# A change to a kernel

A Trainium2 kernel in raw Bass. Each change is traced through the code before it is run; then its result is given, and at the end why.

## The inputs

From the reference program:

~~~python
D_MODEL = 1024
BATCH = 1
SEQ = 256
DEPTH = 2
N_MIXERS = 2
N_POOL_LAYERS = (DEPTH + 1) // 2
N_DN_LAYERS = DEPTH // 2
RMS_EPS = 1e-6
POOL_WINDOWS = (2, 4, 8, 16)
POOL_GROUPS = len(POOL_WINDOWS)
POOL_GROUP_DIM = D_MODEL // POOL_GROUPS
DN_HEAD_DIM = 128
DN_HEADS = D_MODEL // DN_HEAD_DIM
DN_KEY_DIM = DN_HEADS * DN_HEAD_DIM
DN_CONV = 4
DN_CHUNK = 64
DN_IN_DIM = 4 * DN_KEY_DIM + 2 * DN_HEADS
DENSE_FF = 2816
N_EXPERTS = 8
TOP_K = 2
EXPERT_FF = 3584
DEPTH_2 = 1
MEM_LEN = 256
HD = 64
SB_HEADS = 8
FOX_HEADS = 8
MEM_HEADS = 4
MEM_HD = 128
D_SB = SB_HEADS * HD
D_FOX = FOX_HEADS * HD
D_MEM = MEM_HEADS * MEM_HD
N_BRANCH = 3
D_FF = 4 * D_MODEL
BLOCK_Q = 128
EPS = 1e-6
NEG_INF = -1e30
SPLITS = (D_SB, D_SB, D_SB, D_FOX, D_FOX, D_FOX, FOX_HEADS, D_MEM, N_BRANCH * D_MODEL)
D_IN = sum(SPLITS)
_drawn_inputs = setup_inputs
def setup_inputs(seed=0):
    out = dict(first_inputs(seed))
    for name, value in second_inputs(seed + 1).items():
        if name != "x":
            out[name + "_2"] = value
    return out
def setup_inputs(seed=0):
    import zlib
    import numpy as np
    out = dict(_drawn_inputs(seed))
    spreads = {}
    factors = {'g_mix_norm_2': 5.423,
     'g_mem_norm_2': 8.0,
     'g_fox_q_2': 8.0,
     'g_fox_k_2': 8.0,
     'g_mem_q_2': 8.0,
     'g_mem_k_2': 8.0,
     'g_mlp_norm_2': 9.36}
    for name, (base, spread) in spreads.items():
        noise = np.random.default_rng([zlib.crc32(name.encode()), seed]).standard_normal(out[name].shape)
        drawn = base * np.exp(spread * noise) if base else spread * noise
        out[name] = __import__('jax').numpy.asarray(drawn.astype(out[name].dtype))
    for name, factor in factors.items():
        out[name] = (out[name] * factor).astype(out[name].dtype)
    return out
~~~

## The kernel

This version passes the check below. Parts that the changes do not touch are left out, as marked.

~~~python
from contextlib import ExitStack
import numpy as np
import concourse.bass as bass
from concourse import mybir
F32 = mybir.dt.float32
FR = mybir.dt.float32r
I32 = mybir.dt.int32
ALU = mybir.AluOpType
ACT = mybir.ActivationFunctionType
AX = mybir.AxisListType.X
P = 128
D = 1024
S = 256
NT = S // P
KD = D // P
CB = 512
KC = 4
EPS = 1e-6
# ... lines 19 to 82 left out
    def block(name, w, c0, n, rows, k0=0, first_sizes=()):
# ... lines 84 to 101 left out
    for hf, (f0, blocks) in enumerate(FF_HALVES):
# ... lines 103 to 129 left out
    for hf in range(2):
# ... lines 131 to 139 left out
def build(nc, t, out):
    with ExitStack() as ctx:
        def sb(name, shape, dt=F32):
            return ctx.enter_context(nc.sbuf_tensor(name, shape, dt))
        def sem(name):
            return ctx.enter_context(nc.semaphore(name))
# ... lines 146 to 158 left out
        small = sb("small", [P, 336])
# ... lines 160 to 163 left out
        def at(name, shape, off, dt=F32):
            return nc.alloc_sbuf_tensor_at(name, shape, dt, offset=area + int(off * 1024))
        hid1 = at("hid1", [P, 16, S], 0, FR)
        hid2 = at("hid2", [P, 16, S], 16, FR)
# ... lines 168 to 203 left out
        mem_sq = at("mem_sq", [P, D], 0)
        h_sq = at("h_sq", [P, D], 16)
# ... lines 206 to 223 left out
        hs = small[:, 144:208].rearrange("p (a b) -> p a b", a=4)
        st = small[:, 208:272].rearrange("p (a b) -> p a b", a=16)
        dnv = small[:, 80:336].rearrange("p (a b) -> p a b", a=16)
        (V_BETA, V_X, V_M, V_E, V_G, V_GC, V_GL, V_EGC, V_EKD, V_SS, _, V_R, _, V_TMP, _, V_EA) = range(16)
# ... lines 228 to 236 left out
        NORMS = ("n0", "n1", "n2", "n3", "mm", "fin", "m2", "m3")
        def cells(tag, j):
            c = 8 * NORMS.index(tag) + 2 * j
            return small[:, c:c + 2]
# ... lines 241 to 245 left out
        for _, _, _, kc, n in pieces:
            stream.append((t["tiles"][_at:_at + P * kc * n].rearrange("(p x) -> p x", p=P), kc, n))
            _at += P * kc * n
        HEADED = {"mk": (k_memT, 128, "mem_k"), "sbq": (q_sbT, 0, None), "sbk": (k_sbT, 0, None),
                  "fxq": (q_foxT, 64, "fox_q"), "fxk": (k_foxT, 64, "fox_k"), "mq": (q_memT, 128, "mem_q")}
        KEPT = {"mv": v_mem, "sbv": v_sb, "fxv": v_fox}
        NORMED = [n for n in ("mk", "fxq", "fxk", "mq")]
# ... lines 253 to 256 left out
        WIDTH = {"sb": SB_HD, "fx": SB_HD, "mm": MEM_HD}
        QUERY_TILES = {"fx": (slice(0, P), slice(P, 3 * P)), "mm": (slice(0, S), slice(S, 2 * S))}
        O_OF = {"sb": o_sb, "fx": o_fox, "mm": o_mem}
# ... lines 260 to 273 left out
        tp_free = {"A": sem("tp_free_act"), "D": sem("tp_free_dve")}
        acc_free = {"A": sem("acc_free_act"), "D": sem("acc_free_dve")}
# ... lines 276 to 288 stand in the diff
        route_act = sem("route_act")
        route_dve = sem("route_dve")
        items_ready = sem("items_ready")
# ... lines 292 to 304 left out
        moe_done = sem("moe_done")
        mem_loaded = sem("mem_loaded")
# ... lines 307 to 312 stand in the diff
        sb_l = sem("sb_l")
        sb_sp = sem("sb_sp")
# ... lines 315 to 321 left out
        small_act = sem("small_act")
        small_dve = sem("small_dve")
# ... lines 324 to 331 left out
        rs_ready = sem("rs_ready")
        block = ctx.enter_context(nc.Block())
# ... lines 334 to 344 left out
        def _(pe):
# ... lines 346 to 353 left out
            def result(name):
                _, _, owner, n = batch_of[name]
                pe.wait_ge(tp_free[owner], n)
# ... lines 357 to 363 left out
            def tile(name, j, a1, a2, turned=None, ready=None, mid=None):
                banks, n, tiles = group_of[name][0], cbs[name][2], tiles_of[name]
                i, kc = tiles[j], stream[tiles[j]][1]
                k0 = sum(stream[q][1] for q in tiles[:j])
                assert i == len(tiles_done)
                tiles_done.append(i)
                s = i % SPL
                pe.wait_ge(split_hi, i + 1)
                if turned:
                    result((turned, (k0 + kc - 1) // 2))
                if ready:
                    ready(k0 + kc - 1)
                for tt in range(NT):
                    for k in range(kc):
                        ch = k0 + k
                        b1 = w_hi[:, s, k * n:k * n + n]
                        o = banks[tt][:, 0:n]
                        x1 = a1[:, ch, tt * P:tt * P + P]
                        x2 = a2[:, ch, tt * P:tt * P + P]
                        nc.tensor.matmul(o, x1, b1, start=j == 0 and k == 0, stop=False)
                        nc.tensor.matmul(o, x2, b1, start=False, stop=False)
                    if mid and tt == 0:
                        mid()
                pe.wait_ge(split_lo, i + 1)
                for tt in range(NT):
                    for k in range(kc):
                        b2 = w_lo[:, s, k * n:k * n + n]
                        x1 = a1[:, k0 + k, tt * P:tt * P + P]
                        last = nc.tensor.matmul(banks[tt][:, 0:n], x1, b2, start=False,
                                                stop=j == len(tiles) - 1 and k == kc - 1)
                last.then_inc(used, 1)
# ... lines 395 to 453 left out
            def deltanet():
# ... lines 455 to 474 left out
                for c in range(1, 8):
# ... lines 476 to 486 left out
                    if c == 2:
                        pe.wait_ge(small_dve, 2)
# ... lines 489 to 498 left out
                    if c == 7:
                        pe.wait_ge(rs_ready, 1)
# ... lines 501 to 593 left out
                nc.tensor.matmul(b[:, 0:8], C("before"), sel[0], start=True, stop=True)
                nc.tensor.matmul(b[:, 8:16], C("ones"), sel[0], start=True, stop=False)
                nc.tensor.matmul(b[:, 8:16], C("before"), sel[1], start=False, stop=True)
# ... lines 597 to 701 left out
            def second_block():
                def turn_heads(name):
                    if HEADED[name][1]:
                        pe.wait_ge(h_scaled, NORMED.index(name) + 1)
# ... lines 706 to 807 left out
                for br, (o, done) in enumerate(((o_sb, ("out", HEADS2.index(("sb", 7)))), (o_fox, ("out", HEADS2.index(("fx", 7)))),
                                                 (o_mem, ("out", HEADS2.index(("mm", 3)))))):
                    result(done)
                    for j in range(2):
                        b = tp_bank(("oT", br, j), "D")
                        for k in range(2):
                            for tt in range(NT):
                                ch = 2 * j + k
# ... lines 816 to 833 left out
                tile(out1, 1, xT1, xT2, mid=lambda: turn_norm("m3", h, (0,), (acc_free["D"], added(out0))))
                for hf in range(2):
                    def turn(b):
                        pe.wait_ge(relu_sq, 2 * (4 * hf + b + 1))
                        for tt in range(NT):
                            bk = tp_bank((("fhid", hf, b), tt), "D")
# ... lines 840 to 842 left out
                    if hf == 0:
                        up0, up1 = ("f_up", 0, 0), ("f_up", 0, 1)
                        begin(up0, "A")
                        tile(up0, 0, xT1, xT2, turned="m3")
                        turn_norm("m3", h, (1,), (acc_free["D"], 0, added(out1)))
                        begin(up1, "A")
                        tile(up1, 0, xT1, xT2)
                        tile(up0, 1, xT1, xT2, turned="m3")
                        tile(up1, 1, xT1, xT2)
                        turn(0)
                    for b in range(0 if hf else 2, 4):
# ... lines 854 to 866 stand in the diff
                for j in range(2):
                    ch = 2 * g + j
                    nc.tensor.matmul(b[:, j * S:j * S + S], pool_u[:, 0, ch * P:ch * P + P], pool_m[:, 0, g, :],
                                     start=True, stop=False)
                    last = nc.tensor.matmul(b[:, j * S + P:j * S + S], pool_u[:, 1, ch * P:ch * P + P],
                                            pool_m[:, 1, g, P:S], start=False, stop=True)
                last.then_inc(tp_done, 1)
            def pool_out(c):
# ... lines 875 to 880 left out
                result(("pool", 2 * c + 1))
                s = i % SPL
                for tt in range(NT):
                    for w in range(2):
                        for k in range(2):
                            ch = 4 * c + 2 * w + k
# ... lines 887 to 894 left out
            gemm(("pool_in", 0), "A", xT1, xT2, ready=lambda ch: pe.wait_ge(x_split, ch + 1))
# ... lines 896 to 910 left out
            tile(gate0, 0, xT1, xT2, turned="n1")
# ... lines 912 to 914 left out
            tile(gate0, 1, xT1, xT2, turned="n1")
            tile(up0, 1, xT1, xT2)
            for hf, (f0, blocks) in enumerate(FF_HALVES):
# ... lines 918 to 926 left out
                down0, down1 = ("down", hf, 0), ("down", hf, 1)
# ... lines 928 to 941 left out
        def _(sp):
            def load(tiles):
                for i in tiles:
# ... lines 945 to 947 left out
                    sp.dma_start(raw[:, i % RAW, 0:kc * n], src).then_inc(landed[i % RAW], 16)
# ... lines 949 to 961 left out
            sp.dma_start(row[:], t["rows"].broadcast_to((P, N_ROW))).then_inc(setup, 16)
# ... lines 963 to 972 left out
            sp.wait_ge(items_ready, 1)
            last = sp.value_load(item_i[0:1, 13:14], min_val=NE - 1, max_val=MAX_ITEMS - 1)
            def load_item(i, end):
                now = sp.value_load(item_i[0:1, bass.ds(i, 1)], min_val=0, max_val=NE - 1)
                after = sp.value_load(item_i[0:1, bass.ds(i + 1, 1)], min_val=0, max_val=NE - 1)
                for j in range(RAW, end):
# ... lines 979 to 981 left out
                    sp.wait_ge(items_ready, 1)
# ... lines 983 to 994 left out
        def _(act):
            act.wait_ge(first_in, 16)
            told = {}
            state = {"split": 0, "limit": NA, "own": 0, "hi": 0}
            def tell(ins, signal):
                told[signal] = told.get(signal, 0) + 1
                ins.then_inc(signal, 1)
                act.wait_ge(signal, told[signal])
            def own(ins):
                tell(ins, a_own)
            def split_to(n):
                n = min(n, state["limit"])
                for i in range(state["split"], n):
                    _, kc, w = stream[i]
# ... lines 1009 to 1019 left out
            def batch(name):
                b, n, _, _ = batch_of[name]
# ... lines 1022 to 1025 left out
                act.wait_ge(acc_free["D"], group_of[name][3])
            def norm_squares(tag, src, squares_to=None):
# ... lines 1028 to 1040 stand in the diff
                for p in [2 * half + q for half in halves for q in range(2)]:
                    b = batch((tag, p))
# ... lines 1043 to 1046 left out
                    for j in range(2):
                        tell(nc.scalar.activation(xT1[:, 2 * p + j, :], b[:, j * S:j * S + S], ACT.Copy,
                                                  scale=G(gain, step * (2 * p + j))), hi_out)
            def transition(tag, gain, end, complete):
                split_to(end + 1)
                norm_turn(tag, gain, halves=(0,))
                split_to(end + 3)
                complete()
# ... lines 1055 to 1061 stand in the diff
            def keep(name, dst):
                tell(nc.scalar.activation(dst, batch(name)[:, :].rearrange("p (a b) -> p a b", a=4), ACT.Copy),
                     tp_free["A"])
            def deltanet():
                def conv(c):
                    for j in range(2):
                        b = batch(("conv", c, j))
                        for k in range(2):
                            ch = 4 * c + 2 * j + k
                            tell(nc.scalar.activation(qkvT[ch // 8][:, ch % 8, :], b[:, k * S:k * S + S], ACT.Copy,
                                                      scale=G("conv", 4 * ch + 3)), hi_out)
                    for j in range(2):
                        result(("conv", c, j))
                        ch = 4 * c + 2 * j
                        x = qkvT[ch // 8][:, ch % 8:ch % 8 + 2, :]
                        tell(nc.scalar.activation(x, x, ACT.Silu), silu_done)
                for c in range(8):
                    banks = after(("dn_in", c))
                    if c < 6:
# ... lines 1081 to 1084 left out
                        norm_used("n2")
                        for tt in range(NT):
                            tell(nc.scalar.activation(xn[:, c % 2, tt * CB:tt * CB + CB], banks[tt][:, :], ACT.Copy,
                                                      scale=root("n2", tt)), acc_free["A"] if tt else a_own)
                    else:
                        for tt in range(NT):
                            tell(nc.scalar.activation(z_s[:, tt, (c - 6) * CB:(c - 5) * CB], banks[tt][:, :], ACT.Silu,
                                                      scale=root("n2", tt)), acc_free["A"] if tt else a_own)
                    if c == 1:
                        result("ba")
                        own(nc.scalar.activation(dnv[:, V_BETA, :], dnv[:, V_BETA, :], ACT.Exp, scale=-1.0))
                        own(nc.scalar.activation(dnv[:, V_EA, 0:8], R("alog"), ACT.Exp))
                        act.wait_ge(small_dve, 1)
                        own(nc.scalar.activation(dnv[:, V_E, :], dnv[:, V_E, :], ACT.Exp))
                        tell(nc.scalar.activation(dnv[:, V_E, :], dnv[:, V_E, :], ACT.Ln, bias=1.0), small_act)
                    if 1 <= c <= 6:
                        conv(c - 1)
                    if c == 4:
                        for m in range(2):
# ... lines 1104 to 1113 stand in the diff
                    for tt in range(NT):
                        for hg in range(2):
                            keep((n, tt, hg), dst[:, tt, 4 * hg:4 * hg + 4, :])
                for tt in range(NT):
                    for hg in range(2):
                        act.wait_ge(dec_min, 2 * tt + hg + 1)
                        x = buf["dec", tt, hg][:, :, :]
                        tell(nc.scalar.activation(x, x, ACT.Exp), dec_exp)
# ... lines 1122 to 1127 left out
                for tt in range(NT):
                    for hg in range(2):
                        keep(("vnew", tt, hg), buf["X", tt, hg][:, :, :])
                    if tt == 0:
                        for hg in range(2):
# ... lines 1133 to 1148 stand in the diff
                    b = batch(("gather", half))
                    tell(nc.scalar.activation(xT1[:, 4 * half:4 * half + 4, 0:P],
# ... lines 1151 to 1158 left out
                    split(j, 0)
                act.wait_ge(mem_loaded, 32)
# ... lines 1161 to 1169 stand in the diff
                    def split_until(j):
                        for k in range(at_[0], j):
# ... lines 1172 to 1206 left out
                act.wait_ge(moe_done, 1)
            def second_block():
# ... lines 1209 to 1215 stand in the diff
                    norm_used(norm)
                    if name in KEPT:
                        for tt in range(NT):
                            tell(nc.scalar.activation(KEPT[name][:, tt, :], banks[tt][:, :], ACT.Copy,
                                                      scale=root(norm, tt)), acc_free["A"] if tt else a_own)
                        return
                    x = xn[:, STAGE[name], :]
                    for tt in range(NT):
                        tell(nc.scalar.activation(x[:, tt * CB:tt * CB + CB], banks[tt][:, :], ACT.Copy,
                                                  scale=root(norm, tt)), acc_free["A"] if tt else a_own)
                    if name != "mk":
                        head_roots(name)
                def head_roots(name):
                    x = xn[:, STAGE[name], :]
                    if name in NORMED:
                        q = NORMED.index(name)
                        if q:
# ... lines 1233 to 1246 stand in the diff
                    if name in HEADED and prev[c % 2]:
                        split_to(group_of["b_in", name][1] + SPL - 1)
                        result(("heads", prev[c % 2], 1))
                    if name in HEADED:
                        prev[c % 2] = name
                    if c == 1:
                        split_to(group_of["b_in", name][1] + SPL - 1)
                        act.wait_ge(fox_dve, 1)
                        own(nc.scalar.activation(fx[:, F_E, :], fx[:, F_E, :], ACT.Exp))
                        tell(nc.scalar.activation(fx[:, F_E, :], fx[:, F_E, :], ACT.Ln, bias=1.0), fox_act)
                    headed(name)
                def scores(u):
                    kind, hh = HEADS2[u]
                    x = heads_in[:, u % 8, :]
                    if kind == "sb":
                        if u >= 8:
                            result(("out", u - 8))
# ... lines 1264 to 1300 left out
                for c in range(2):
                    for br in range(3):
# ... lines 1303 to 1307 left out
                        for tt in range(NT):
                            tell(nc.scalar.activation(gate2[:, tt, :], banks[tt][:, :], ACT.Sigmoid,
                                                      scale=root("m2", tt)), acc_free["A"] if tt else a_own)
# ... lines 1311 to 1318 left out
                for hf in range(2):
# ... lines 1320 to 1324 left out
                    for b in range(4):
# ... lines 1326 to 1328 left out
                        for tt in range(NT):
                            tell(nc.scalar.activation(gate_s[:, tt, :], banks[tt][:, :], ACT.Relu,
                                                      scale=root("m3", tt)), acc_free["A"] if tt else a_own)
# ... lines 1332 to 1336 left out
            def x_high(k):
                act.wait_ge(x_in[(k >= 2) + (k >= 4)], 16)
                nc.scalar.activation(xT1[:, k, :], x_T[:, k, :], ACT.Copy, scale=G("mix0", k)).then_inc(hi_out, 1)
                told[hi_out] = told.get(hi_out, 0) + 1
            for k in range(KD):
                x_high(k)
# ... lines 1343 to 1349 stand in the diff
                for tt in range(NT):
                    tell(nc.scalar.activation(pool_u[:, tt, c * CB:c * CB + CB], banks[tt][:, :], ACT.Copy,
                                              scale=root("n0", tt)), acc_free["A"] if tt else a_own)
# ... lines 1353 to 1356 left out
            transition("n1", "ffn0", group_of["pool_out", 1][1], lambda: act.wait_ge(h_done, 4))
            norm_used("n1")
# ... lines 1359 to 1361 left out
            for hf, (f0, blocks) in enumerate(FF_HALVES):
                nb = len(blocks)
                def hidden(b):
                    for tt in range(NT):
                        bk = batch((("hid", hf, b), tt))
                        n = cbs["up", hf, b][2] // P
                        tell(nc.scalar.activation(hid1[:, 4 * b:4 * b + n, tt * P:tt * P + P],
                                                  bk[:, 0:n * P].rearrange("p (k c) -> p k c", k=n), ACT.Copy), hi_out)
                for b in range(nb):
# ... lines 1371 to 1375 left out
                    for tt in range(NT):
                        tell(nc.scalar.activation(gate_s[:, tt, 0:n], banks[tt][:, 0:n], ACT.Silu, scale=root("n1", tt)),
# ... lines 1378 to 1382 left out
            transition("n2", "mix1", group_of["down", 1, 1][1],
                       lambda: act.wait_ge(acc_free["D"], group_of["down", 1, 1][3]))
# ... lines 1385 to 1390 stand in the diff
            told = {}
            state = {"split": 0, "limit": NA, "own": 0, "hi": 0, "sq": 0, "rs": 0, "acc": 0}
            def tell(ins, signal):
                told[signal] = told.get(signal, 0) + 1
                ins.then_inc(signal, 1)
                dve.wait_ge(signal, told[signal])
            def own(ins):
                tell(ins, d_own)
            def split_to(n):
                n = min(n, state["limit"])
                for i in range(state["split"], n):
                    _, kc, w = stream[i]
# ... lines 1403 to 1410 left out
                return banks
# ... lines 1412 to 1431 stand in the diff
                    if gain is None:
# ... lines 1433 to 1444 left out
            def transition(tag, gain, end, add):
                split_to(end + 1)
                norm_turn(tag, gain, halves=(0,))
# ... lines 1448 to 1457 stand in the diff
            def batch(name):
                b, n, owner, m = batch_of[name]
                assert owner == "D" and m == told.get(tp_free["D"], 0) + 1, name
                dve.wait_ge(tp_done, n)
                return b
            def narrow_batch(name, cols):
                n = cols.stop - cols.start
                tell(nc.vector.tensor_copy(narrow_T[0:n, :], batch((name, "T"))[0:n, 0:S]), tp_free["D"])
# ... lines 1466 to 1476 stand in the diff
                def conv(c):
                    for j in range(2):
                        b = batch(("conv", c, j))
                        high(2)
                        for back in range(1, CONV):
                            for k in range(2):
                                dve.wait_ge(d_own, told[d_own] - (back > 1))
                                ch = 4 * c + 2 * j + k
                                o = qkvT[ch // 8][:, ch % 8, back:S]
                                end = k == 1 and back == CONV - 1
                                nc.vector.scalar_tensor_tensor(
                                    out=o, in0=b[:, k * S:k * S + S - back], scalar=G("conv", 4 * ch + 3 - back),
                                    in1=o, op0=ALU.mult, op1=ALU.add).then_inc(tp_free["D"] if end else d_own, 1)
                                told[tp_free["D"] if end else d_own] += 1
                        dve.wait_ge(d_own, told[d_own])
                        dve.wait_ge(tp_free["D"], told[tp_free["D"]])
                state["limit"] = cbs["dn_in", 7][1]
                for c in range(8):
                    split_to(group_of["dn_in", c][1] + SPL - 1)
                    if c == 0:
# ... lines 1497 to 1500 left out
                        tell(nc.vector.tensor_tensor(wide(V_BETA), ba[:, :, 0, :], roots, ALU.mult), tp_free["D"])
# ... lines 1502 to 1505 left out
                        dve.wait_ge(small_act, 1)
# ... lines 1507 to 1509 left out
                        tell(nc.vector.scalar_tensor_tensor(out=wide(V_G), in0=wide(V_M), scalar=-1.0,
                                                            in1=dnv[:, V_EA, 0:8].unsqueeze(1).broadcast_to((P, NT, 8)),
                                                            op0=ALU.mult, op1=ALU.mult), small_dve)
                    if c == 6:
                        b = batch("ssq")
                        tell(nc.vector.tensor_scalar(dnv[:, V_SS:V_SS + 2, :].rearrange("p m (t h) -> p m t h", t=NT),
                                                     b[:, 0:32].rearrange("p (t m h) -> p m t h", t=NT, m=2),
                                                     EPS, None, ALU.add), tp_free["D"])
                        tell(nc.vector.memset(small[:, 70:71], 0.0), small_dve)
                    if 1 <= c <= 6:
                        conv(c - 1)
                    if c == 2:
                        b = batch("gc")
                        own(nc.vector.tensor_copy(dnv[:, V_GC:V_GC + 2, :], b[:, 0:32].rearrange("p (a b) -> p a b", a=2)))
                        tell(nc.vector.tensor_tensor(dnv[:, V_EKD, :], b[:, 16:32], dnv[:, V_GC, :], ALU.subtract),
                             tp_free["D"])
                        tell(nc.vector.memset(small[:, 70:71], 0.0), small_dve)
                    if c == 5:
# ... lines 1528 to 1544 stand in the diff
                    return m.unsqueeze(1).broadcast_to((P, 4, P))
                def level(l, tt, hg):
# ... lines 1547 to 1580 left out
                for tt in range(NT):
# ... lines 1582 to 1599 left out
                    for hg in range(2):
                        o = xn[:, tt, hg * CB:hg * CB + CB].rearrange("p (a b) -> p a b", a=4)
                        if tt:
                            tell(nc.vector.tensor_tensor(o, bank4(("o", tt, hg)), o, ALU.add), tp_free["D"])
                        else:
                            tell(nc.vector.tensor_copy(o, bank4(("o", tt, hg))), tp_free["D"])
                        tell(nc.vector.memset(small[:, 70:71], 0.0), o_done)
                state["limit"] = NA
# ... lines 1608 to 1615 stand in the diff
                        (P, HEADS, P)), ALU.mult), xn_done)
                split_to(cbs["dn_in", 7][1] + 1)
# ... lines 1618 to 1620 left out
            def experts():
                norm_turn("n3", "ffn1")
                dve.wait_ge(gain_in, 16)
# ... lines 1624 to 1630 stand in the diff
                     tp_free["D"])
                own(nc.vector.tensor_tensor(lg, lg, R("router_b").unsqueeze(1).broadcast_to((P, NT, NE)), ALU.add))
                jlt = C("jlt").rearrange("p (a b) -> p a b", a=NE)
                jlt2 = jlt.unsqueeze(1).broadcast_to((P, NT, NE, NE))
                big, tie = (rt[:, q:q + NT * NE, :].rearrange("p (t a) b -> p t a b", t=NT) for q in (R_BIG, R_TIE))
                other = lg.unsqueeze(2).broadcast_to((P, NT, NE, NE))
                this = lg.unsqueeze(3).broadcast_to((P, NT, NE, NE))
# ... lines 1638 to 1640 left out
                own(nc.vector.tensor_tensor(big, big, tie, ALU.add))
                own(nc.vector.tensor_reduce(rt[:, R_RANK:R_RANK + 2, :], big, AX, ALU.add))
# ... lines 1643 to 1645 left out
                tell(nc.vector.tensor_tensor(rt[:, R_EXP:R_EXP + 2, :], lg,
                                             rt[:, R_MAX, 0:2].unsqueeze(2).broadcast_to((P, NT, NE)), ALU.subtract),
# ... lines 1648 to 1688 left out
                for q, table in ((R_BIG, item_pos), (R_TIE, item_gate)):
                    x = rt[:, q:q + NT * more, :].rearrange("p (t r) e -> p t r e", t=NT)
                    own(nc.vector.tensor_tensor(x, table[:, :, 0:NE].unsqueeze(2).broadcast_to((P, NT, more, NE)),
                                                ind.unsqueeze(1).broadcast_to((P, NT, more, NE)), ALU.mult))
                    own(nc.vector.tensor_reduce(table[:, :, NE:NE + more], x, AX, ALU.add))
                own(nc.vector.tensor_scalar(item_pos[:, :, NE:NE + more], item_pos[:, :, NE:NE + more], float(P), None,
# ... lines 1695 to 1705 left out
                def split(j, i):
                    dve.wait_ge(m_hi, i * MT + (j + 1))
                    nc.vector.tensor_tensor(w_lo[:, j % SPL, :], raw[:, j % RAW, :], w_hi[:, j % SPL, :],
# ... lines 1709 to 1715 stand in the diff
                    reads = [0]
                    def split_until(j):
# ... lines 1718 to 1720 left out
                    def read(ins):
                        reads[0] += 1
                        ins.then_inc(m_read, 1)
# ... lines 1724 to 1735 left out
                    for f in range(FB):
# ... lines 1737 to 1748 left out
                        if f == FB - 2:
                            picks = [0]
                            def done(ins):
                                picks[0] += 1
                                ins.then_inc(m_pick, 1)
# ... lines 1754 to 1767 left out
                for tt in range(NT):
                    dve.wait_ge(m_tp, n * M_BANKS + (tt + 1))
                    hh = h[:, tt, CB:D]
                    ins = nc.vector.tensor_tensor(hh, tp[tt][:, :], hh, ALU.add)
                    if tt:
                        tell(ins, moe_done)
                    else:
                        own(ins)
            def second_block():
# ... lines 1777 to 1783 stand in the diff
                def headed(name):
                    dst, size, gain = HEADED[name]
                    if size:
                        q = NORMED.index(name)
                        n = NT * CB // size
                        dve.wait_ge(h_square, 2 * (q + 1))
                        own(nc.vector.tensor_reduce(hs[:, 0, 0:n], head_sq[:, :, :].rearrange(
                            "p t (a b) -> p (t a) b", b=size), AX, ALU.add))
# ... lines 1792 to 1800 stand in the diff
                def turned(name):
                    dst, size, gain = HEADED[name]
                    for j in range(2):
                        b = batch(("heads", name, j))[:, :].rearrange("p (a b) -> p a b", a=2)
                        o = dst[:, 2 * j:2 * j + 2, :]
                        tell(nc.vector.tensor_scalar(o, b, G(gain), None, ALU.mult) if size
# ... lines 1807 to 1813 stand in the diff
                    split_to(group_of["b_in", name][1] + SPL - 1)
                    if c == 2:
                        b = batch("cumf")
                        tell(nc.vector.tensor_copy(fx[:, F_CUM, :], b[:, 0:16]), tp_free["D"])
                    if c == 0:
                        turned("mk")
                    elif B_IN[c - 1][0] in HEADED:
                        turned(B_IN[c - 1][0])
                    if c == 1:
                        wide = lambda v: fx[:, v, :].rearrange("p (t h) -> p t h", t=NT)
                        b = narrow_batch("forget", FORGET)
                        tell(nc.vector.tensor_tensor(wide(F_NLF), b[:, 0:16].rearrange("p (t h) -> p t h", t=NT),
                                                     cells("m2", 2).unsqueeze(2).broadcast_to((P, NT, 8)), ALU.mult),
                             tp_free["D"])
                        own(nc.vector.tensor_tensor(wide(F_NLF), wide(F_NLF),
                                                    R("forget").unsqueeze(1).broadcast_to((P, NT, 8)), ALU.add))
# ... lines 1830 to 1852 left out
                        tell(nc.vector.tensor_copy(x[:, 0:2 * S], b[:, :]), tp_free["D"])
# ... lines 1854 to 1927 left out
                for hf in range(2):
# ... lines 1929 to 1946 left out
                    for c in range(2):
                        add_to_h(("f_down", hf, c), c)
                        if hf:
                            tell(nc.vector.memset(small[:, 70:71], 0.0), out_done)
            def add_to_h(name, c):
                banks = after(name)
                for tt in range(NT):
                    hh = h[:, tt, c * CB:c * CB + CB]
                    tell(nc.vector.tensor_tensor(hh, banks[tt][:, :], hh, ALU.add), acc_free["D"] if tt else d_own)
# ... lines 1956 to 1960 left out
            for k in range(KD):
# ... lines 1962 to 1968 stand in the diff
                tell(nc.vector.tensor_tensor(mix2[:, 2 * g:2 * g + 2, :], b[:, :].rearrange("p (a b) -> p a b", a=2),
                                             mix1[:, 2 * g:2 * g + 2, :].bitcast(F32), ALU.subtract), tp_free["D"])
            def pool_add(c):
                banks, end = group_of["pool_out", c][:2]
                dve.wait_ge(used, end)
                for tt in range(NT):
                    tell(nc.vector.tensor_tensor(pool_t[:, tt, :], banks[tt][:, :], R("scale")[:, c * CB:c * CB + CB],
                                                 ALU.mult), acc_free["D"] if tt else d_own)
                for tt in range(NT):
                    hh = h[:, tt, c * CB:c * CB + CB]
                    tell(nc.vector.tensor_tensor(hh, hh, pool_t[:, tt, :], ALU.add), h_done)
# ... lines 1980 to 2065 left out
~~~

## The check

Each version is built for the chip and then run in the instruction-level simulator with its race detector on. The run must end, and the outputs must be finite and agree with the reference within bounds. A version can fail by a data race, a semaphore race, a deadlock, NaN or inf, wrong values, a read of memory that it has not written, or a refusal by the build. The simulator fills memory that was never written with NaN and refuses most reads of bytes that still belong to an earlier tile.

## Change 1, to the kernel above

~~~diff
--- before.py
+++ after.py
@@ -276,13 +276,11 @@
         a_own = sem("a_own")
         d_own = sem("d_own")
         sq_done = sem("sq_done")
-        rs_done = sem("rs_done")
         xn_done = sem("xn_done")
         norm_ready = sem("norm_ready")
         hi_out = sem("hi_out")
         out_done = sem("out_done")
         out_sent = sem("out_sent")
-        v_done = sem("v_done")
         h_done = sem("h_done")
         silu_done = sem("silu_done")
         gain_in = sem("gain_in")
@@ -307,6 +305,7 @@
         h_square = sem("h_square")
         h_sq_v = sem("h_sq_v")
         h_rs = sem("h_rs")
+        p_own = sem("p_own")
         h_scaled = sem("h_scaled")
         fox_dve = sem("fox_dve")
         fox_act = sem("fox_act")
@@ -854,13 +853,12 @@
                         gemm(("f_up", hf, b), "A", xT1, xT2)
                         if b:
                             turn(b - 1)
-                    result((("fhid", hf, 2), 1))
                     down0 = ("f_down", hf, 0)
                     begin(down0, "D")
                     for j in range(4):
                         if j == 2:
                             turn(3)
-                        tile(down0, j, hid1, hid2, ready=(lambda ch: result((("fhid", hf, 3), 1))) if j == 3 else None)
+                        tile(down0, j, hid1, hid2, ready=lambda ch: result((("fhid", hf, ch // 4), 1)))
                     gemm(("f_down", hf, 1), "D", hid1, hid2)
             def mix(g):
                 b = tp_bank(("pool", g), "D")
@@ -1028,13 +1026,6 @@
                 for tt in range(NT):
                     tell(nc.scalar.activation(xn[:, tt, :] if squares_to is None else squares_to, src[:, tt, :], ACT.Square,
                                               accum_out=cells(tag, 0)[:, tt:tt + 1]), sq_done)
-            def norm_power(tag):
-                act.wait_ge(v_done, NORMS.index(tag) + 1)
-                own(nc.scalar.activation(cells(tag, 2), cells(tag, 1), ACT.Ln))
-                tell(nc.scalar.activation(cells(tag, 2), cells(tag, 2), ACT.Exp, scale=-0.5), rs_done)
-            def norm_root(tag, src, squares_to=None):
-                norm_squares(tag, src, squares_to)
-                norm_power(tag)
             def norm_used(tag):
                 act.wait_ge(norm_ready, NORMS.index(tag) + 1)
             def norm_turn(tag, gain, step=1, halves=(0, 1)):
@@ -1055,7 +1046,6 @@
                 norm_squares(tag, h)
                 norm_turn(tag, gain, halves=(1,))
                 split_to(end + 4)
-                norm_power(tag)
             def result(name):
                 _, _, owner, n = batch_of[name]
                 act.wait_ge(tp_free[owner], n)
@@ -1104,10 +1094,7 @@
                             tell(nc.scalar.activation(squares[:, 8 * m:8 * m + 8, :], qkvT[m][:, :, :], ACT.Square),
                                  o_squared)
                     if c == 6:
-                        act.wait_ge(small_dve, 4)
-                        own(nc.scalar.activation(dnv[:, V_R:V_R + 2, :], dnv[:, V_SS:V_SS + 2, :], ACT.Ln))
-                        tell(nc.scalar.activation(dnv[:, V_R:V_R + 2, :], dnv[:, V_R:V_R + 2, :], ACT.Exp, scale=-0.5),
-                             small_act)
+                        act.wait_ge(small_dve, 3)
                         own(nc.scalar.activation(dnv[:, V_EGC, :], dnv[:, V_GC, :], ACT.Exp))
                         tell(nc.scalar.activation(dnv[:, V_EKD, :], dnv[:, V_EKD, :], ACT.Exp), small_act)
                 for n, dst in (("vn", vn), ("kn", kn)):
@@ -1133,16 +1120,13 @@
                             keep(("state", 0, hg), memory_s[:, 4 * hg:4 * hg + 4, :])
                     act.wait_ge(o_done, 2 * tt + 2)
                     tell(nc.scalar.activation(o_sq[tt][:, :], xn[:, tt, :], ACT.Square), o_squared)
-                act.wait_ge(small_dve, 5)
-                own(nc.scalar.activation(dnv[:, V_R, :], dnv[:, V_SS, :], ACT.Ln))
-                tell(nc.scalar.activation(dnv[:, V_R, :], dnv[:, V_R, :], ACT.Exp, scale=-0.5), small_act)
                 norm_turn("o", "dn_norm", 0)
             def experts():
                 act.dma_start(R("scale"), t["rows2"].broadcast_to((P, D))).then_inc(gain_in, 16)
                 split_to(group_of[("dn_out", 1)][1] + SPL)
                 norm_turn("n3", "ffn1")
                 whole(("dn_out", 1))
-                norm_root("n3", h, mem_sq[:, :])
+                norm_squares("n3", h, mem_sq[:, :])
                 act.wait_ge(route_dve, 2)
                 tell(nc.scalar.activation(rt[:, R_EXP:R_EXP + 2, :], rt[:, R_EXP:R_EXP + 2, :], ACT.Exp), route_act)
                 for half in range(2):
@@ -1161,9 +1145,7 @@
                 for tt in range(NT):
                     tell(nc.scalar.activation(mem_sq[:, :].rearrange("p (k c) -> p k c", k=KD), mem_in[tt], ACT.Square,
                                               accum_out=cells("mm", 0)[:, tt:tt + 1]), sq_done)
-                act.wait_ge(v_done, NORMS.index("mm") + 1)
-                own(nc.scalar.activation(cells("mm", 2), cells("mm", 1), ACT.Ln))
-                tell(nc.scalar.activation(cells("mm", 2), cells("mm", 2), ACT.Exp, scale=-0.5), rs_done)
+                act.wait_ge(items_ready, 1)
                 n = n_items(act)
                 with act.Fori(0, n) as i:
                     at_ = [SPL]
@@ -1209,7 +1191,7 @@
                 state["limit"] = len(stream)
                 norm_turn("mm", "mem2")
                 split_to(NA + SPL)
-                norm_root("fin", h)
+                norm_squares("fin", h)
                 def headed(name):
                     banks = after(("b_in", name))
                     norm = "mm" if name in ("mk", "mv") else "m2"
@@ -1233,14 +1215,10 @@
                             act.wait_ge(h_sq_v, q)
                         for tt in range(NT):
                             tell(nc.scalar.activation(head_sq[:, tt, :], x[:, tt * CB:tt * CB + CB], ACT.Square), h_square)
-                        act.wait_ge(h_sq_v, q + 1)
-                        n = NT * CB // HEADED[name][1]
-                        own(nc.scalar.activation(hs[:, 1, 0:n], hs[:, 0, 0:n], ACT.Ln))
-                        tell(nc.scalar.activation(hs[:, 1, 0:n], hs[:, 1, 0:n], ACT.Exp, scale=-0.5), h_rs)
                 headed("mk")
                 headed("mv")
                 norm_turn("m2", "mix2")
-                norm_root("m2", h, h_sq[:, :])
+                norm_squares("m2", h, h_sq[:, :])
                 head_roots("mk")
                 prev = {0: None, 1: "mk"}
                 for c, (name, _) in enumerate(B_IN):
@@ -1343,7 +1321,7 @@
                 split_to({0: 1, 1: 2, 3: 3, 7: 4}.get(k, 0))
             split_to(cbs["pool_in", 1][1])
             act.wait_ge(h_in, 16)
-            norm_root("n0", h)
+            norm_squares("n0", h)
             norm_used("n0")
             for c in range(2):
                 banks = after(("pool_in", c))
@@ -1385,6 +1363,49 @@
             deltanet()
             experts()
             second_block()
+        @block.gpsimd
+        def _(pool):
+            told = {}
+            def tell(ins, signal):
+                told[signal] = told.get(signal, 0) + 1
+                ins.then_inc(signal, 1)
+                pool.wait_ge(signal, told[signal])
+            def own(ins):
+                tell(ins, p_own)
+            def like(v):
+                x = small[:, 72:73]
+                return x.broadcast_to(v.shape) if len(v.shape) == 2 else x.unsqueeze(1).broadcast_to(v.shape)
+            def inverse_root(y, v, u):
+                own(nc.gpsimd.tensor_tensor(y, v, like(v), ALU.pow))
+                own(nc.gpsimd.tensor_tensor(u, y, y, ALU.mult))
+                own(nc.gpsimd.tensor_tensor(u, u, v, ALU.mult))
+                own(nc.gpsimd.tensor_scalar(u, u, -0.5, 1.5, ALU.mult, ALU.add))
+                return nc.gpsimd.tensor_tensor(y, y, u, ALU.mult)
+            def norm_root(tag):
+                ss, v, y, u = (cells(tag, j) for j in range(4))
+                pool.wait_ge(sq_done, 2 * (NORMS.index(tag) + 1))
+                own(nc.gpsimd.tensor_scalar(v, ss, 1.0 / D, EPS, ALU.mult, ALU.add))
+                tell(inverse_root(y, v, u), norm_ready)
+            own(nc.gpsimd.memset(small[:, 72:73], -0.5))
+            for tag in ("n0", "n1", "n2"):
+                norm_root(tag)
+            pool.wait_ge(small_dve, 4)
+            own(inverse_root(dnv[:, V_R:V_R + 2, :], dnv[:, V_SS:V_SS + 2, :], dnv[:, V_TMP:V_TMP + 2, :]))
+            tell(nc.gpsimd.tensor_scalar(dnv[:, V_R, :], dnv[:, V_R, :], float(P) ** -0.5, None, ALU.mult), rs_ready)
+            pool.wait_ge(small_dve, 5)
+            tell(inverse_root(dnv[:, V_R, :], dnv[:, V_SS, :], dnv[:, V_TMP, :]), rs_ready)
+            for tag in ("n3", "mm", "fin", "m2"):
+                norm_root(tag)
+            for q, name in enumerate(NORMED):
+                n = NT * CB // HEADED[name][1]
+                pool.wait_ge(h_sq_v, q + 1)
+                y = hs[:, 1, 0:n]
+                if name in ("fxq", "mq"):
+                    own(inverse_root(y, hs[:, 0, 0:n], hs[:, 2, 0:n]))
+                    tell(nc.gpsimd.tensor_scalar(y, y, float(HEADED[name][1]) ** -0.5, None, ALU.mult), h_rs)
+                else:
+                    tell(inverse_root(y, hs[:, 0, 0:n], hs[:, 2, 0:n]), h_rs)
+            norm_root("m3")
         @block.vector
         def _(dve):
             dve.wait_ge(first_in, 16)
@@ -1412,20 +1433,8 @@
             def high(n=1):
                 state["hi"] += n
                 dve.wait_ge(hi_out, state["hi"])
-            def norm_value(tag):
-                k = NORMS.index(tag) + 1
-                dve.wait_ge(sq_done, 2 * k)
-                tell(nc.vector.tensor_scalar(cells(tag, 1), cells(tag, 0), 1.0 / D, EPS, ALU.mult, ALU.add), v_done)
-            def norm_newton(tag):
-                v, y, u = (cells(tag, j) for j in range(1, 4))
-                dve.wait_ge(rs_done, NORMS.index(tag) + 1)
-                own(nc.vector.tensor_tensor(u, y, y, ALU.mult))
-                own(nc.vector.tensor_tensor(u, u, v, ALU.mult))
-                own(nc.vector.tensor_scalar(u, u, -0.5, 1.5, ALU.mult, ALU.add))
-                tell(nc.vector.tensor_tensor(y, y, u, ALU.mult), norm_ready)
-            def norm_root(tag):
-                norm_value(tag)
-                norm_newton(tag)
+            def norm_used(tag):
+                dve.wait_ge(norm_ready, NORMS.index(tag) + 1)
             def norm_turn(tag, gain, step=1, halves=(0, 1)):
                 for p in [2 * half + q for half in halves for q in range(2)]:
                     b = batch_of[tag, p][0]
@@ -1448,10 +1457,9 @@
                 split_to(end + 2)
                 add()
                 split_to(end + 3)
-                norm_value(tag)
                 norm_turn(tag, gain, halves=(1,))
                 split_to(end + 4)
-                norm_newton(tag)
+                norm_used(tag)
             def result(name):
                 _, _, owner, n = batch_of[name]
                 dve.wait_ge(tp_free[owner], n)
@@ -1466,11 +1474,6 @@
                 return batch(name)
             def bank4(name):
                 return batch(name)[:, :].rearrange("p (a b) -> p a b", a=4)
-            def newton(y, v, u):
-                own(nc.vector.tensor_tensor(u, y, y, ALU.mult))
-                own(nc.vector.tensor_tensor(u, u, v, ALU.mult))
-                own(nc.vector.tensor_scalar(u, u, -0.5, 1.5, ALU.mult, ALU.add))
-                own(nc.vector.tensor_tensor(y, y, u, ALU.mult))
             def deltanet():
                 def wide(v):
                     return dnv[:, v, :].rearrange("p (t h) -> p t h", t=NT)
@@ -1528,17 +1531,13 @@
                         tell(nc.vector.tensor_copy(narrow_T[0:2 * HEADS, :], batch("ssqT")[0:2 * HEADS, 0:S]),
                              tp_free["D"])
                     if c == 7:
-                        dve.wait_ge(small_act, 2)
-                        newton(dnv[:, V_R:V_R + 2, :], dnv[:, V_SS:V_SS + 2, :], dnv[:, V_TMP:V_TMP + 2, :])
-                        tell(nc.vector.tensor_scalar(dnv[:, V_R, :], dnv[:, V_R, :], float(P) ** -0.5, None, ALU.mult),
-                             rs_ready)
                         for m in range(2):
                             for p in range(4):
                                 b = batch(("unit", m, p))
                                 x = qkvT[m][:, 2 * p:2 * p + 2, :]
                                 tell(nc.vector.tensor_tensor(x, b[:, :].rearrange("p (a b) -> p a b", a=2), x, ALU.mult),
                                      tp_free["D"])
-                dve.wait_ge(small_act, 3)
+                dve.wait_ge(small_act, 2)
                 def by_token(v, tt, hg):
                     return dnv[:, v, tt * 8 + 4 * hg:tt * 8 + 4 * hg + 4].unsqueeze(2).broadcast_to((P, 4, P))
                 def by_head(m):
@@ -1608,8 +1607,7 @@
                 head_sums(1)
                 tell(nc.vector.tensor_scalar(dnv[:, V_SS, :], dnv[:, V_SS, :], 1.0 / P, EPS, ALU.mult, ALU.add), small_dve)
                 own(nc.vector.tensor_tensor(xn[:, 1, :], xn[:, 1, :], z_s[:, 1, :], ALU.mult))
-                dve.wait_ge(small_act, 4)
-                newton(dnv[:, V_R, :], dnv[:, V_SS, :], dnv[:, V_TMP, :])
+                dve.wait_ge(rs_ready, 2)
                 for tt in range(NT):
                     o = xn[:, tt, :].rearrange("p (a b) -> p a b", a=HEADS)
                     tell(nc.vector.tensor_tensor(o, o, dnv[:, V_R, 8 * tt:8 * tt + 8].unsqueeze(2).broadcast_to(
@@ -1624,7 +1622,7 @@
                 for tt in range(NT):
                     tell(nc.vector.tensor_tensor(xn[:, tt, :], h[:, tt, :], R("scale"), ALU.mult), xn_done)
                 b = narrow_batch("router", ROUTER)
-                norm_root("n3")
+                norm_used("n3")
                 lg = rt[:, R_LG:R_LG + 2, :]
                 tell(nc.vector.tensor_tensor(lg, b[:, 0:16].rearrange("p (a b) -> p a b", a=2),
                                              cells("n3", 2).unsqueeze(2).broadcast_to((P, NT, NE)), ALU.mult),
@@ -1709,7 +1707,7 @@
                                             ALU.subtract).then_inc(m_lo, 1)
                 for j in range(SPL):
                     split(j, 0)
-                norm_root("mm")
+                norm_used("mm")
                 n = n_items(dve)
                 with dve.Fori(0, n) as i:
                     at_ = [SPL]
@@ -1777,7 +1775,7 @@
                 state["limit"] = len(stream)
                 norm_turn("mm", "mem2")
                 split_to(NA + SPL)
-                norm_root("fin")
+                norm_used("fin")
                 for tt in range(NT):
                     tell(nc.vector.scalar_tensor_tensor(out=h[:, tt, :], in0=h[:, tt, :], scalar=root("fin", tt),
                                                         in1=R("final"), op0=ALU.mult, op1=ALU.mult), h_done)
@@ -1792,9 +1790,6 @@
                         tell(nc.vector.tensor_scalar(hs[:, 0, 0:n], hs[:, 0, 0:n], 1.0 / size, EPS, ALU.mult, ALU.add),
                              h_sq_v)
                         dve.wait_ge(h_rs, q + 1)
-                        newton(hs[:, 1, 0:n], hs[:, 0, 0:n], hs[:, 2, 0:n])
-                        if name in ("fxq", "mq"):
-                            own(nc.vector.tensor_scalar(hs[:, 1, 0:n], hs[:, 1, 0:n], float(size) ** -0.5, None, ALU.mult))
                         x = xn[:, STAGE[name], :].rearrange("p (a b) -> p a b", b=size)
                         tell(nc.vector.tensor_tensor(x, x, hs[:, 1, 0:n].unsqueeze(2).broadcast_to((P, n, size)),
                                                      ALU.mult), h_scaled)
@@ -1807,7 +1802,7 @@
                              else nc.vector.tensor_copy(o, b), tp_free["D"])
                 split_to(group_of["b_in", "mv"][1] + SPL - 1)
                 norm_turn("m2", "mix2")
-                norm_root("m2")
+                norm_used("m2")
                 headed("mk")
                 state["limit"] = cbs["b_in", B_IN[-1][0]][1]
                 for c, (name, _) in enumerate(B_IN):
@@ -1962,7 +1957,7 @@
                 x_low(k)
                 split_to({0: 1, 1: 2, 3: 3, 7: 4}.get(k, 0))
             split_to(cbs["pool_in", 1][1])
-            norm_root("n0")
+            norm_used("n0")
             def mix_low(g):
                 b = batch_of["pool", g][0]
                 high()
~~~

### Trace

1. Hunks in order.
 - Semaphores: `rs_done` and `v_done` go; `p_own` comes.
 - PE, second FFN: `result((("fhid", hf, 2), 1))` goes; every `tile(down0, j, ...)` gets a `ready` wait on block `ch // 4`.
 - ACT: `norm_power` and `norm_root` go, and `transition` loses its last line; `small_dve` wait 4 becomes 3; both V_R Ln/Exp pairs go; `mm` now waits `items_ready`; the Ln/Exp in `head_roots` goes.
 - A new gpsimd block uses `small[:, 72:73]`, cells 0 to 3 of each norm, dnv rows 9 to 14, `hs`, and signals `norm_ready`, `rs_ready`, `h_rs`, `p_own`.
 - DVE: `norm_value`, `norm_newton` and `newton` go and `norm_used` comes; `small_act` 3 becomes 2; `rs_ready` 2 replaces `small_act` 4; head Newton goes.

2. PE tiles. There are four `down0` tiles, and `ready(k0 + kc - 1)` with kc = KC = 4 passes ch = 3, 7, 11, 15, hence blocks 0, 1, 2, 3. Tile j reads `a1[:, ch, ...]` and `a2` for chunks 4j to 4j+3. Is each chunk waited for? `result` waits `tp_free[owner]` at the count of (block, tt = 1). DVE finishes tt = 0 earlier in its own stream, and `tell` waits after each. The key form matches the old `(("fhid", hf, 3), 1)`. The lambda is called inside `tile`, so `hf` is current.

3. Could the moved wait block PE? For j = 2 it comes after `turn(3)`, and fhid block 2 was turned before the down tiles. Block 3 keeps its wait at j = 3. The other waits are earlier counts, so no new cycle arises.

4. Operands on Pool. All are SBUF slices of `small`, none in PSUM, which GpSimd may not touch. `like(v)`: for cells v is (P, 2), and `x.broadcast_to` gives (P, 2). For `dnv[:, V_SS:V_SS + 2, :]` v is (P, 2, 16), and `x.unsqueeze(1)` gives (P, 1, 1) broadcast to it. `dnv[:, V_SS, :]` and `hs[:, 0, 0:n]` are 2-D. `ALU.pow` as a `tensor_tensor` operation on this engine: the Trainium skill does not say. It computes v to the power -0.5 with v at least EPS, so it is positive and finite; a Newton step follows.

5. Same-engine order on Pool. The Trainium skill warns on its GPSIMD page that consecutive Pool instructions are no barrier between cores. Every step sits in `own`, which waits on `p_own`; the last multiply goes out through `own` or `tell`. Partitions match as well.

6. Column 72. Cells run from 0 to 8*7 + 7 = 63, dummy memsets use 70, and dnv starts at 80. No printed line touches 72; other uses of 64 to 79 may be left out. The memset precedes all pow reads by its own wait.

7. Norm chain. ACT increments `sq_done` twice per norm in order n0, n1, n2, n3, mm, fin, m2, m3. Pool waits 2, 4, 6, then 8, 10, 12, 14, then 16, and its order n0..n2, DeltaNet, n3, mm, fin, m2, heads, m3 follows the program. `norm_ready` has only Pool as incrementer, values 1 to 8. Which DVE reads of `root` lost their implied order? `n0`, `n3`, `mm`, `fin` and `m2` each show `norm_used` in place, and `transition` ends with it. ACT already had `norm_used` before its printed reads. The m3 call sites are left out.

8. h written after squares. ACT reads h in `norm_squares("fin", h)`; DVE rescales h only after `norm_used("fin")`, which needs Pool, which needed both squares. The same chain covers n1, n2 and n3.

9. `small_dve` counts: 1 releases ACT's Exp of V_E, V_G gives 2 (PE waits 2 at c == 2), the gc memset gives 3, ssq gives 4, the last V_SS gives 5. ACT's EGC and EKD need V_GC and V_EKD, both complete before 3. So 3 suffices. Pool waits 4 for V_SS rows 9 and 10, and 5 for the second.

10. `small_act` now counts softplus 1, EKD 2. DVE waits 1 and then 2, so EKD is covered. Waits on it by other engines are not printed.

11. dnv rows. Pool writes V_R 11, 12 and V_TMP 13, 14, and reads 9, 10; V_EA is 15, and ACT at that time uses 5, 7, 8. No overlap. Is the second V_R write ordered behind readers of the first? PE waits `rs_ready` 1, its unit batches go to DVE by `tp_done`, and DVE later raises `small_dve` to 5, on which Pool waits. V_SS is overwritten along the same chain.

12. `rs_ready`: Pool raises 1 after the scaled V_R and 2 after the second root. DVE's wait 2 stands before it reads V_R; PE's wait 1 can be met only by the first increment or later ones of the same ordered engine.

13. ACT at the expert loop. The old `v_done` wait also ordered `n_items(act)` after the item table. `act.wait_ge(items_ready, 1)` replaces it, the value SP uses before `value_load(item_i...)`. ACT's entry is no longer behind DVE's first splits; in-loop slot guards are left out. DVE still enters only after `norm_used("mm")`, so it cannot overtake the squares in `mem_sq`.

14. After n3, the removed wait leaves `act.wait_ge(route_dve, 2)` next, and DVE raises that after `norm_used("n3")`: stronger than what went.

15. Heads. ACT squares into `head_sq`, and for q > 0 it still waits `h_sq_v` q first, which DVE raises after reducing. Staging slot reuse waits `result(("heads", prev[c % 2], 1))`. Pool writes `hs[:, 1]` for q after `h_sq_v` q+1, which follows DVE's `h_scaled` of q-1, its last read. DVE rewrites `hs[:, 0]` only after `h_rs` q. n is 8 or 16, inside the row of 16.

16. ACT after the last head: does anything overwrite `head_sq` before DVE reads it? PE waits `h_scaled` before turning a normed head, and score batches reach ACT through later PE results, so the printed chain holds; the placement of `head_sq` is left out.

17. Deadlock. Pool waits only on ACT and DVE signals. `fin` needs ACT after `moe_done`, which needs no later Pool signal. DVE waits `norm_ready` 6 while ACT has issued squares without waiting on DVE's next step. No cycle is seen.

18. Weighing: no fault followed from the printed lines. The riskiest new access is Pool's second write of V_R, closed by `pool.wait_ge(small_dve, 5)`; the remaining doubt is `ALU.pow` on Pool and the unprinted slot guards in the expert loop. The forecast is a pass.

Verdict before the run: it passes the check (chance of passing: 77 in 100).

### Result

The version passed the check. It also gave the right result on a Trainium2 chip.

## Why change 1 passed

A near version failed with a data race:

~~~text
RaceCondition: Single-core race (core 0)
READ(item_i_104) without proper synchronization with prior op WRITE(item_i_104) which is DVE instruction #413, but this READ is only synchronized with DVE instructions through #394.
Prior Instruction I-10372 : DVE TensorCopy wait:S[d_own]>=136 out=[dt.int32@item_i_104_set:[[16, 128], [1, 16]]] in=[dt.float32@item_f_103_set:[[16, 128], [1, 16]]]  update:S[items_ready]++1
Current Instruction I-8099 : ACT TensorLoad wait:S[sq_done]>=10 out=[R[Activation_tmp_load_item_i_104_8098]] in=[dt.int32@item_i_104_set+12:[[16, 1], [1, 1]]] 
~~~

From that version to this one:

~~~diff
--- before.py
+++ after.py
@@ -1146,4 +1146,5 @@
                     tell(nc.scalar.activation(mem_sq[:, :].rearrange("p (k c) -> p k c", k=KD), mem_in[tt], ACT.Square,
                                               accum_out=cells("mm", 0)[:, tt:tt + 1]), sq_done)
+                act.wait_ge(items_ready, 1)
                 n = n_items(act)
                 with act.Fori(0, n) as i:
~~~

The riskiest spot is ACT's entry to the expert loop. `n_items(act)` loads the item count from `item_i`, which DVE writes.

Before the change, ACT waited there for `v_done`, at `NORMS.index("mm") + 1` = 5. DVE raised that count in `norm_value("mm")`, called from `norm_root("mm")` after the first expert splits, so the wait also covered DVE's earlier item table. The change moves that arithmetic to Pool, which starts it on ACT's own `sq_done`. ACT then has nothing from DVE between its squares and the load. The new `act.wait_ge(items_ready, 1)` restores the order.

The near version differs by that line alone, and its message fits. DVE's TensorCopy writes `item_i` and updates `items_ready`. ACT's TensorLoad reads `item_i_104_set+12` after waiting for nothing later than `S[sq_done]>=10`, which is 2 × 5, its own squares. ACT is ordered after DVE only through #394, and the write is #413.

The deciding rule is that a read on one engine needs a wait on the writer's completion. The architecture page says engines synchronise only through semaphores, and the message applies it. On a chip the near version could likely read a stale count; not run. This version also gave the right result on the chip.

The trace in hindsight. The forecast was right. Step 13 decided it: it saw that the old `v_done` wait "also ordered `n_items(act)` after the item table" and named the line that replaces it. The weighing ranked Pool's second write of V_R as riskiest instead; step 11's chain for that write holds.

One false step. Step 17: "Pool waits only on ACT and DVE signals"; `tell` also makes Pool wait on its own `p_own`, `norm_ready`, `rs_ready` and `h_rs`, each just after the increment it needs, so no cycle follows.

The run settles `ALU.pow` on Pool, left open in step 4, for build, simulator and chip. Steps 6, 7, 10, 13 and 16 rested partly on left-out lines: column 72, the m3 calls, other `small_act` waits, slot guards and the place of `head_sq`.

To carry over. When a computation moves to another engine and a wait on the old engine goes with it, list everything that engine had written before the removed signal and check that each later reader still waits for it, including register loads of loop counts.
